# A change to a kernel

A Trainium2 kernel in raw Bass. Each change is traced through the code before it is run; then its result is given, and at the end why.

## The inputs

From the reference program:

~~~python
D_MODEL = 1024
BATCH = 1
SEQ = 1024
DEPTH = 1
CTX_LEN = 256
GRID_W = 64
EPS = 1e-6
N_MOD = 6
A_WIDTH = D_MODEL
A_GROUPS = 8
A_GROUP_DIM = A_WIDTH // A_GROUPS
A_CHUNK = 128
B_HEADS = 4
B_DK = D_MODEL // 2 // B_HEADS
B_DV = D_MODEL // B_HEADS
B_QK_WIDTH = B_HEADS * B_DK
B_V_WIDTH = B_HEADS * B_DV
GATE_RANK = 16
GATE_TEMP = 16.0
GLA_CHUNK = 64
D_FF = ((8 * D_MODEL // 3 + 255) // 256) * 256
IN_SIZES = (A_WIDTH, A_WIDTH, B_QK_WIDTH, B_QK_WIDTH, B_V_WIDTH, B_V_WIDTH,
            GATE_RANK, GATE_RANK, D_MODEL, D_MODEL)
_first_inputs = first_inputs
_narrow_inputs = first_inputs
LRU_WIDTH = D_MODEL
LRU_HEADS = 16
LRU_BLOCK = LRU_WIDTH // LRU_HEADS
CONV_WIDTH = 4
CONV_LEFT = 2
RGLRU_C = 8.0
N_DIR = 2
N_HEADS = 16
N_KV_HEADS = 4
HEAD_DIM = 64
GROUP = N_HEADS // N_KV_HEADS
WINDOW = 128
BLOCK = 128
D_FF_2 = ((8 * D_MODEL // 3 + 255) // 256) * 256
N_BRANCH = 2
Q_W = N_HEADS * HEAD_DIM
KV_W = N_KV_HEADS * HEAD_DIM
NEG_INF = -1e30
def setup_inputs(seed=0):
    out = dict(first_inputs(seed))
    for name, value in second_inputs(seed + 1).items():
        if name != "x":
            out[name + "_2"] = value
    return out
def setup_inputs(seed=0):
    import zlib
    import numpy as np
    out = dict(_drawn_inputs(seed))
    spreads = {}
    factors = {'b_alpha_f': 7.525,
     'b_alpha_b': 5.873,
     'b_gate_2': 33.739,
     'lru_ba_2': 61.502,
     'lru_bx_2': 42.102,
     'attn_sink_2': 8.0}
    for name, (base, spread) in spreads.items():
        noise = np.random.default_rng([zlib.crc32(name.encode()), seed]).standard_normal(out[name].shape)
        drawn = base * np.exp(spread * noise) if base else spread * noise
        out[name] = __import__('jax').numpy.asarray(drawn.astype(out[name].dtype))
    for name, factor in factors.items():
        out[name] = (out[name] * factor).astype(out[name].dtype)
    return out
~~~

## The kernel

This version passes the check below. Parts that the changes do not touch are left out, as marked.

~~~python
from contextlib import ExitStack
import numpy as np
import concourse.bass as bass
from concourse import mybir
F = mybir.dt.float32
R = mybir.dt.float32r
I32 = mybir.dt.int32
ALU = mybir.AluOpType
ACT = mybir.ActivationFunctionType
AX = mybir.AxisListType
T = 1024
TC = 256
# ... lines 13 to 16 left out
NT = 4
# ... lines 18 to 24 left out
    def up(self):
        self.n += 1
        self.ends[self.engine] = self.now()
        return self.sem, self.step
    def at(self, k):
        return self.sem, (self.base + k * self.step if k > 0 else 0)
    def now(self):
        return self.at(self.n)
class Plan:
    pass
# ... lines 35 to 37 left out
    def wait_ge(self, sem, value):
        if self.seen.get(id(sem), 0) < value:
            self.seen[id(sem)] = value
            self.engine.wait_ge(sem, value)
# ... lines 42 to 46 left out
        self.bank_free, self.mm, self.ev = [], None, None
        self.kind, self.dst, self.off, self.scale = "plain", None, 0, 1.0
        self.starts, self.turned_before, self.split_before = False, None, None
        self.slot, self.slot_free = 0, []
        self.vq, self.vq_free, self.tr, self.tc, self.turn_free = 0, [], None, None, []
def weight_order():
    order = [("al", 0)]
# ... lines 54 to 69 left out
    order = []
# ... lines 71 to 76 left out
def beside(n_fill, work, rate, due=0.0):
    order, at = [], 0
    for j in range(n_fill):
        order.append(("fill", j))
        due += rate
        while due >= 1:
            due -= 1
            if at < len(work):
                order.append(work[at])
                at += 1
    return order + work[at:]
def program(nc, D, out):
    pe, ac, dv, po, sp = nc.tensor, nc.scalar, nc.vector, nc.gpsimd, nc.sync
    PEW, ACW, DVW, POW, SPW = Waiter(pe), Waiter(ac), Waiter(dv), Waiter(po), Waiter(sp)
# ... lines 91 to 93 left out
    def sig(engine, name):
        if spare[engine]:
            return spare[engine].pop()
        step = 16 if engine in ("in", "out") else 1
        made["sems"] += 1
        return Sig(nc.alloc_semaphore(f"{engine}_{name}_{made['sems']}"), step, engine, ends)
    def retire(*sigs):
        for s in sigs:
            s.base, s.n, s.planned = s.base + s.n * s.step, 0, 0
            spare[s.engine].append(s)
    top = ExitStack()
    count = [0]
    def alloc(stack, shape, dt, name):
        count[0] += 1
        return stack.enter_context(nc.sbuf_tensor(f"s_{name}{count[0]}", shape, dt))
    def scratch(name, shape, dt=F):
        return nc.dram_tensor("d_" + name, shape, dt, kind="Internal").ap()
    XH = alloc(top, [128, 8, T], R, "xh")
    XL = alloc(top, [128, 8, T], R, "xl")
# ... lines 113 to 116 left out
    ACC = alloc(top, [128, T], F, "acc")
    RB = alloc(top, [128, T], F, "rb")
    ident = alloc(top, [128, 128], F, "ident")
    ones = alloc(top, [128, 128], F, "ones")
    MOD = alloc(top, [128, 48], F, "mod")
    MODC = alloc(top, [128, 16], F, "modc")
    VEC = alloc(top, [128, 240], F, "vec")
# ... lines 124 to 131 left out
    B = [top.enter_context(nc.psum_tensor(f"p_{i}", [128, 512], F)) for i in range(8)]
    V = {}
    at = 0
    for name, n in VECTORS:
        V[name] = at
        at += n
    def vec(name, m):
        return VEC[:, V[name] + m:V[name] + m + 1]
    w_in = [sig("in", f"weight_in{s}") for s in range(NS)]
    w_hi, w_lo = sig("ac", "weight_high"), sig("dv", "weight_low")
    mm = sig("pe", "product")
# ... lines 143 to 145 left out
    stored = [sig("out", f"stored{s}") for s in range(NT)]
    split_hi = sig("ac", "high_part")
    acown, dvown = sig("ac", "own"), sig("dv", "own")
# ... lines 149 to 153 left out
    slot_free = [[] for _ in range(NT)]
    ring = [0]
    written = {}
    XT = [None, None]
# ... lines 158 to 162 left out
        for _ in range(n):
# ... lines 164 to 166 left out
    order = weight_order()
# ... lines 168 to 199 left out
        p.mm = mm.at(more("mm"))
        return p
    def frees(p, engine):
        p.ev = (evA if engine == "A" else evD).at(more("ev" + engine))
        bank_free[p.bank] = [p.ev]
    def products_pe(jobs, mids=None):
        n, c = jobs[0].n, jobs[0].half * jobs[0].n
        H, L = jobs[0].x
        for k in range(8):
            if mids and k in mids:
                mids[k]()
            for t in jobs[0].ready[k]:
                PEW.wait_ge(*t)
            for p in jobs:
                w, o = p.i % NW, B[p.bank][:, 0:n]
                wh, wl = WH[:, w, k * 128:k * 128 + 128], WL[:, w, k * 128:k * 128 + 128]
                if k == 0:
                    for t in p.bank_free:
                        PEW.wait_ge(*t)
                    PEW.wait_ge(*w_hi.at(p.i + 1))
                    PEW.wait_ge(*w_lo.at(p.i + 1))
                pe.matmul(o, wh, H[:, k, c:c + n], start=(k == 0), stop=False)
                pe.matmul(o, wh, L[:, k, c:c + n], start=False, stop=False)
                last = pe.matmul(o, wl, H[:, k, c:c + n], start=False, stop=(k == 7))
                if k == 7:
                    last.then_inc(*mm.up())
# ... lines 226 to 235 left out
        slot_free[s] = [t]
        written.setdefault(key, []).append(t)
        written.setdefault(key[0], []).append(t)
    VF = [ACC[:, 0:512], ACC[:, 512:1024], RB[:, 0:512], RB[:, 512:1024]]
    def plan_fill(items, banks, turn_bank, parts, vf_free):
        jobs, turns, before, first_turn = [], 0, None, planned["tr"]
        def plan_turn(b):
            b.turn_free = bank_free[turn_bank]
            b.tr, b.tc = tr.at(more("tr")), tc.at(more("tc"))
            bank_free[turn_bank] = [b.tc]
            b.slot = take()
            b.slot_free = slot_free[b.slot]
            store_planned(b.slot, (b.key, b.m))
        for name, m, ctx, kind, dst, key, scale, off in items:
            ps = parts(ctx)
            for col, half, n, x, ready in ps:
                p = job(name, m, banks[len(jobs) % len(banks)], col, n, half, x, ready)
                frees(p, "D" if kind == "split" else "A")
                p.kind, p.dst, p.key, p.scale, p.off = kind, dst, key, scale, off
                p.starts = (col == ps[0][0])
                if before is not None and before.kind == "turned":
                    plan_turn(before)
                    p.turned_before = before
                p.split_before = before if before is not None and before.kind == "split" else None
                if kind == "split":
# ... lines 261 to 266 stand in the diff
                    p.vq = turns % 4
                    p.vq_free = vf_free if turns < 4 else [tr.at(first_turn + turns - 3)]
                    turns += 1
                else:
                    p.slot = take()
                    p.slot_free = slot_free[p.slot]
                    store_planned(p.slot, (key, m))
                jobs.append(p)
                before = p
            used[p.i] = p.mm
        return jobs
    def fill_pe(p, turn_bank):
        products_pe([p])
        b = p.turned_before
        if b:
            PEW.wait_ge(*b.ev)
# ... lines 283 to 285 left out
            for c in range(b.n // 128):
                last = pe.transpose(B[turn_bank][:, c * 128:c * 128 + 128], VF[b.vq][:, c * 128:c * 128 + 128], ident[:])
# ... lines 288 to 317 left out
        dv.scalar_tensor_tensor(out=TMP[:, p.slot2, 0:p.n].bitcast(R), in0=B[p.bank][:, 0:p.n], scalar=p.scale, in1=TMP[:, p.slot, 0:p.n],
                                op0=ALU.mult, op1=ALU.subtract).then_inc(*evD.up())
# ... lines 320 to 350 left out
    def ended(*outs):
        return [ends[e] for e in ("pe", "ac", "dv", "po") if e in ends] + [s.now() for s in outs]
    def stage0():
# ... lines 354 to 356 left out
        AD = alloc(p0, [128, 2, 2048], F, "ad")
# ... lines 358 to 362 left out
        ad_in = [sig("in", f"ad{k}") for k in range(2)]
        silu = sig("ac", "silu_c")
        ada = sig("pe", "ada")
        squares, added = sig("ac", "squares"), sig("dv", "squares_added")
# ... lines 367 to 380 left out
        which = {"c": 0, 0: 1, 1: 2}
# ... lines 382 to 518 left out
            dv.tensor_scalar(BG2[:, :], VEC[:, V["bg"] + 8:V["bg"] + 16], 0.5, None, ALU.mult).then_inc(*const.up())
# ... lines 520 to 574 left out
        DG = alloc(p1, [128, 2, 512], F, "dg")
        cmask = alloc(p1, [128, 512], F, "cmask")
        cb = alloc(p1, [128, 1024], F, "cb")
# ... lines 578 to 618 left out
        items = [("k", 3, True, "plain", dK, "k", 1.0, 0)]
        items += [("vv", m, True, "turned", dV, "v", 1.0, 0) for m in range(8)]
        items += [("q", m, False, "plain", dQ, "q", scale_q, TC) for m in range(4)]
        jobs = plan_fill(items, [0, 1, 2], 3, parts, [x_lo.at(24)])
        units = [(d, h, part) for d in range(2) for h in range(4) for part in range(3)]
        steps = beside(len(jobs), [("side", s) for s in range(33)], 1)
# ... lines 625 to 767 left out
        gone = ended(*d_out)
# ... lines 769 to 787 left out
        b_in, k_in, q_in, v_in, am_in = (sigs2("in", n) for n in ("gate", "key", "query", "value", "mask"))
# ... lines 789 to 797 left out
        parts = lambda ctx: [(TC, 0, 512, (XH, XL), XT[0]), (TC + 512, 1, 512, (XH, XL), XT[1])]
        old_banks = [list(t) for t in bank_free]
        items = [("v", m, False, "turned", dVm, "vm", 1.0, TC) for m in range(8)]
        items += [("u", m, False, "plain", dU, "u", 1.0, TC) for m in range(8)] + [("r", m, False, "plain", dR, "r", 1.0, TC) for m in range(8)]
        jobs = plan_fill(items, [0, 1], TB, parts, [tr.at(planned["tr"])])
# ... lines 803 to 811 left out
        work = a[:2]
        for x in range(2, len(a) + 2):
            work += ([a[x]] if x < len(a) else []) + ([b[x - 2]] if x - 2 < len(b) else [])
        steps = beside(len(jobs), [("scan", w) for w in work], 98 / 48)
# ... lines 816 to 822 left out
        last = {6: old_banks[6], 7: old_banks[7]}
# ... lines 824 to 1048 left out
        gone = ended()
# ... lines 1050 to 1070 left out
        biased, ready = sig("dv", "biased"), sig("dv", "mlp_out")
        squares, scaled = sig("ac", "head_squares"), sig("dv", "heads_scaled")
        parts = lambda ctx: [(TC, 0, 512, (XH, XL), XT[0]), (TC + 512, 1, 512, (XH, XL), XT[1])]
        mix_free = [bank_free[3], bank_free[4]]
        items = [("ga", m, False, "plain", dGA, "ga", 1.0, TC) for m in range(8)]
        items += [("gb", m, False, "plain", dGB, "gb", 1.0, TC) for m in range(8)]
        jobs = plan_fill(items, [0, 1], 2, parts, [])
        work = []
# ... lines 1079 to 1084 left out
        steps = beside(len(jobs), work, 57 / 30)
# ... lines 1086 to 1245 left out
        gone = ended(*mo_out)
# ... lines 1247 to 1252 left out
    sq, sumP, sumD = sig("ac", "square"), sig("po", "squares_summed"), sig("dv", "squares_summed")
# ... lines 1254 to 1260 left out
    def plan_square(m, h, src, total):
        s = Plan()
        s.m, s.h, s.src, s.sq = m, h, src, sq.due()
        s.slot = None
        s.sum = s.sq
        if m:
            s.slot, s.free = take_slot()
            s.sum = total.due()
            slot_free[s.slot] = [s.sum]
        return s
    def square_act(s, acc, free, scale=1.0):
        ACW.wait_ge(*s.src)
        c = slice(512 * s.h, 512 * s.h + 512)
        if s.slot is None:
            for t in free:
                ACW.wait_ge(*t)
            ac.activation(acc[:, c], RES[:, s.m, c], ACT.Square, scale=scale).then_inc(*sq.up())
        else:
            for t in s.free:
                ACW.wait_ge(*t)
            ac.activation(TMP[:, s.slot, :], RES[:, s.m, c], ACT.Square, scale=scale).then_inc(*sq.up())
    def square_pool(s, before):
        if s.slot is not None:
            a = ACC[:, 512 * s.h:512 * s.h + 512]
# ... lines 1285 to 1293 stand in the diff
    def columns_pe(acc, h, total, at):
        PEW.wait_ge(*total)
# ... lines 1296 to 1300 left out
    def diagonal_dve(o, r, ready):
        DVW.wait_ge(*ready)
        dv.tensor_tensor(o.rearrange("p (c t) -> p c t", c=4), ident[:, :].rearrange("p (o t) -> p o t", o=1).to_broadcast([128, 4, 128]),
                         r.rearrange("p (c o) -> p c o", o=1).to_broadcast([128, 4, 128]), ALU.mult).then_inc(*diag.up())
# ... lines 1305 to 1309 left out
    def sums_pe(c):
        columns_pe(ACC, c.h, c.total, 0)
        bank_free[6 + c.h] = [c.rooted]
# ... lines 1313 to 1356 left out
    def norm_dve(n, scale, shift, hook=None):
# ... lines 1358 to 1391 left out
        merged = sig("dv", "merged")
# ... lines 1393 to 1405 left out
        last = [wa[-2][2][1].mm, wa[-1][2][1].mm]
# ... lines 1407 to 1409 left out
        last = [wb[-2][2][1].mm, wb[-1][2][1].mm]
# ... lines 1411 to 1413 left out
        for pairs, key, src in ((wa, "ga", dGA), (wb, "gb", dGB)):
# ... lines 1415 to 1519 left out
        pairs = plan_pairs(name)
        arrived, squares, ready = [], {}, {}
# ... lines 1522 to 1532 left out
        s0 = plan_sums(0, squares[(7, 0)].sum)
# ... lines 1534 to 1612 left out
    def ffn(one, two, gate_first, gain, ready, late, acc_free, rb_scale, hooks):
        events, done, f_token, f_free = [], {}, {}, [None] * 4
        last_x = [None, None]
        sums, sums2 = {}, {}
# ... lines 1617 to 1683 left out
        def second_pe(e):
            for j in e.js:
                o = B[j.bank][:, :]
                for x, (i, t) in enumerate(zip(e.tiles, e.g)):
# ... lines 1688 to 1696 left out
                    last = pe.matmul(o, wl, xh, start=False, stop=(x == 1))
# ... lines 1698 to 1729 left out
        def dve_():
            hooks.start_dve()
            for e in events:
# ... lines 1733 to 1735 left out
                if e.kind == "first":
                    y, c = TMP[:, e.slot, :], slice(512 * e.h, 512 * e.h + 512)
                    DVW.wait_ge(*e.u.mm)
                    DVW.wait_ge(*e.g.ev)
                    dv.tensor_tensor(y, B[e.u.bank][:, :], y, ALU.mult).then_inc(*evD.up())
                    DVW.wait_ge(*e.hi)
                    dv.tensor_tensor(FL[:, e.s, c], y, FH[:, e.s, c].bitcast(F), ALU.subtract).then_inc(*f_lo.up())
                else:
                    for j in e.js:
                        y = RES[:, j.m, 512 * j.h:512 * j.h + 512]
                        DVW.wait_ge(*j.mm)
# ... lines 1747 to 1753 stand in the diff
        def pool_():
            for e in events:
                for j in (e.js if e.kind == "second" and e.last else []):
                    s = sums[(j.m, j.h)]
                    square_pool(s, sums[(j.m - 1, j.h)].sum if j.m else s.sq)
        hooks.sums, hooks.sums2 = sums, sums2
# ... lines 1760 to 1765 left out
        hooks.ended = ended()
# ... lines 1767 to 1825 left out
            dv.tensor_tensor(FN[:, :], VEC[:, V["fin1"]:V["fin1"] + 8], VEC[:, V["nm2"]:V["nm2"] + 8], ALU.mult).then_inc(*gains.up())
# ... lines 1827 to 1834 left out
                dv.scalar_tensor_tensor(out=x, in0=x, scalar=vec("fin1", i), in1=B[6 + h][:, :], op0=ALU.mult, op1=ALU.mult).then_inc(*scaled.up())
# ... lines 1836 to 1857 left out
        k.done = lambda: retire(gains, factors, scaled, *out2)
# ... lines 1859 to 1870 left out
            dv.scalar_tensor_tensor(out=x, in0=x, scalar=vec("nfin", i), in1=B[6 + h][:, :], op0=ALU.mult, op1=ALU.mult).then_inc(*scaled.up())
# ... lines 1872 to 1898 left out
    def stage5(k, gone):
# ... lines 1900 to 1911 left out
        parts = lambda which: halves if which == "both" else halves[:1]
        items = []
        for m in range(1, 8):
# ... lines 1915 to 1923 stand in the diff
        softplus, decay = sig("ac", "softplus"), sig("dv", "decay")
        padded, conv_read, conv = sig("dv", "padded"), sig("dv", "u_read"), sig("dv", "conv")
        b_hi, b_lo, u_hi, u_lo = sig("ac", "gate_weights_high"), sig("dv", "gate_weights_low"), sig("ac", "u_high"), sig("dv", "u_low")
        g_mm, gate = sig("pe", "gate_product"), sig("ac", "gate")
        z_gate, log_a, tanh, exp_a = sig("ac", "z_gate"), sig("dv", "log_decay"), sig("ac", "tanh"), sig("ac", "decay")
        gated, root, drive = sig("dv", "gated"), sig("ac", "beta_root"), sig("dv", "drive")
        gelu, scan, merged, m_out = sig("ac", "gelu"), sig("dv", "scan"), sig("dv", "merged"), sig("out", "merged")
        work = [[("load", 0)], [], [("conv_a", 0)], [("conv_b", 0)], []]
        for m in range(8):
            n = m + 1 if m < 7 else None
# ... lines 1934 to 1940 stand in the diff
        Ig = [RES[:, 4, :], RES[:, 5, :]]
# ... lines 1942 to 1955 stand in the diff
        def old_res(wait):
            for s in k.out2:
                wait(*s.at(2))
        def sp_():
# ... lines 1960 to 1962 left out
            SPW.wait_ge(*padded.at(1))
# ... lines 1964 to 2011 left out
        def lru_act(op):
# ... lines 2013 to 2021 left out
            elif op[0] == "gates":
# ... lines 2023 to 2026 left out
                for w in range(2):
                    for h in range(2):
                        n = 8 * m + 4 * d + 2 * w + h
                        ACW.wait_ge(*g_mm.at(n + 1))
                        ac.activation((Rg if w == 0 else Ig)[d][:, h * 512:h * 512 + 512], B[4 + n % 4][:, :], ACT.Sigmoid,
                                      bias=vec("lba" if w == 0 else "lbx", 8 * d + m)).then_inc(*gate.up())
# ... lines 2033 to 2088 left out
                dv.tensor_scalar(UC, UP[:, 0:T], vec("cw", 4 * m), None, ALU.mult).then_inc(*dvown.up())
                for c in (1, 2):
                    DVW.wait_ge(*dvown.now())
                    dv.scalar_tensor_tensor(out=UC, in0=UP[:, c:c + T], scalar=vec("cw", 4 * m + c), in1=UC, op0=ALU.mult, op1=ALU.add).then_inc(*dvown.up())
            elif op[0] == "conv_b":
                DVW.wait_ge(*dvown.now())
                dv.scalar_tensor_tensor(out=UC, in0=UP[:, 3:3 + T], scalar=vec("cw", 4 * m + 3), in1=UC, op0=ALU.mult, op1=ALU.add).then_inc(*conv_read.up())
                DVW.wait_ge(*conv_read.at(m + 1))
                dv.tensor_scalar(UC, UC, vec("cb", m), None, ALU.add).then_inc(*conv.up())
# ... lines 2098 to 2127 left out
        def dve_():
# ... lines 2129 to 2137 left out
            dv.tensor_tensor(s2, s2, s1, ALU.add).then_inc(*dvown.up())
            DVW.wait_ge(*dvown.now())
            dv.tensor_scalar(SPL[:, :], s2, -8.0, None, ALU.mult).then_inc(*decay.up())
            dv.memset(UP[:], 0.0).then_inc(*padded.up())
# ... lines 2142 to 2147 left out
        def pool_():
# ... lines 2149 to 2152 left out
            for what, w in steps:
                if what == "fill":
# ... lines 2155 to 2164 stand in the diff
        act_()
# ... lines 2166 to 2187 stand in the diff
        units = [(blk, pair, kv) for blk in range(8) for pair in range(2) for kv in range(2)]
        n_units = len(units)
# ... lines 2190 to 2199 stand in the diff
        ready = {"second": (TC + 512, 1, 512, (XH, XL), XT[1]), "new first": (TC, 0, 512, (XH, XL), new[0])}
        items = [("z1b", m, "second", "tanh", dZ1, "z1b", 1.0, TC) for m in range(8)]
# ... lines 2202 to 2208 stand in the diff
            steps += ([("unit", u)] if u >= 0 else []) + [("fill", j) for j in range(16) if places[j] == u]
        def span(u):
            blk = units[u][0]
            k0, k1 = max(0, blk - 1), min(8, blk + 2)
            return k0, (k1 - k0) * 128, (k0 - blk + 1) * 128
        def q_load(u):
            blk, pair, kv = units[u]
            for a in range(4):
                for t in written[("q2", 4 * pair + a)]:
                    POW.wait_ge(*t)
            POW.wait_ge(*sc_mm.at(4 * (u - 2)))
            for y, src in enumerate((dQh, dQl)):
                po.dma_start(QS[u % 3][64 * y:64 * y + 64, :, :],
                             src[4 * pair:4 * pair + 4, 64 * kv:64 * kv + 64, blk * 128:blk * 128 + 128].rearrange("a p t -> p a t")).then_inc(*q_in[u % 3].up())
        def gate_load(g):
            blk, pair = g // 2, g % 2
# ... lines 2225 to 2234 left out
        def sp_():
            for t in gone:
                SPW.wait_ge(*t)
            sp.dma_start(ADD[:], D["alibi"]).then_inc(*ad_in.up())
            for t in written["v2"]:
                SPW.wait_ge(*t)
            sp.dma_start(Vt[:, :, :], dV2.rearrange("c p f -> p c f")).then_inc(*v_in.up())
# ... lines 2242 to 2247 left out
        def scores_pe(u):
            blk, pair, kv = units[u]
            k0, n, a0 = span(u)
# ... lines 2251 to 2275 stand in the diff
            k0, n, a0 = span(2 * g)
            PEW.wait_ge(*copied.at(8 * g + 8))
            PEW.wait_ge(*v_in.at(1))
# ... lines 2279 to 2285 left out
            x.then_inc(*weighed.up())
# ... lines 2287 to 2297 left out
        def turn_act(u):
            k0, n, a0 = span(u)
            ACW.wait_ge(*weighed.at(u // 2))
            for a in range(4):
                ACW.wait_ge(*turned.at(4 * u + a + 1))
# ... lines 2303 to 2315 stand in the diff
            ACW.wait_ge(*merged.at(g + 1))
            ACW.wait_ge(*x_free[blk // 4])
            ac.activation(XH[:, 4 * pair:4 * pair + 4, blk * 128:blk * 128 + 128], ZB[g % 2], ACT.Copy).then_inc(*x_hi.up())
# ... lines 2319 to 2329 left out
                if u < n_units:
                    exps_act(u)
# ... lines 2332 to 2370 stand in the diff
            DVW.wait_ge(*zb_in[s].at(g // 2 + 1))
            dv.scalar_tensor_tensor(out=ZB[s], in0=ZB[s], scalar=1.0, in1=B[7][:, :].rearrange("p (a t) -> p a t", a=4), op0=ALU.add, op1=ALU.mult).then_inc(*gated.up())
            DVW.wait_ge(*gated.at(g + 1))
            DVW.wait_ge(*mb_in[s].at(g // 2 + 1))
            dv.tensor_tensor(ZB[s], ZB[s], MB[s], ALU.add).then_inc(*merged.up())
        def y_dve(g):
            blk, pair = g // 2, g % 2
            c = slice(blk * 128, blk * 128 + 128)
            DVW.wait_ge(*y_x[g][0])
            dv.tensor_tensor(XL[:, 4 * pair:4 * pair + 4, c], ZB[g % 2], XH[:, 4 * pair:4 * pair + 4, c].bitcast(F), ALU.subtract).then_inc(*x_lo.up())
# ... lines 2381 to 2412 stand in the diff
                elif u + 2 < n_units:
                    q_load(u + 2)
# ... lines 2415 to 2420 left out
        for b in (2, 3, 4):
            bank_free[b] = [biased.at(128)]
        bank_free[5] = bank_free[6] = [copied.at(128)]
# ... lines 2424 to 2430 stand in the diff
        gone = attended.gone
        pairs = []
# ... lines 2433 to 2443 left out
        ready, squares = {}, {}
# ... lines 2445 to 2453 left out
        for m in range(8):
            f = Plan()
# ... lines 2456 to 2462 stand in the diff
                j.q, j.lq_free, j.arrived = plan_gate(j.ev)
                ready[(j.m, 1)] = j.ev
                squares[(j.m, 1)] = plan_square(j.m, 1, j.ev, sumP)
        plan_after(pairs[0])
        s0 = plan_sums(0, squares[(7, 0)].sum)
# ... lines 2468 to 2477 left out
        def sp_():
# ... lines 2479 to 2486 left out
            for js in pairs:
                weights_sp(ahead(js[0].i, 2) + NS)
                for j in js:
# ... lines 2490 to 2496 stand in the diff
            for j in js:
                square_act(squares[(j.m, 1)], ACC, [])
# ... lines 2499 to 2512 left out
        def after_dve(js):
            for j in js:
                DVW.wait_ge(*j.mm)
                DVW.wait_ge(*j.arrived)
                dv.tensor_tensor(RES[:, j.m, 512:1024], B[j.bank][:, :], lq[:, j.q, :], ALU.add).then_inc(*evD.up())
        def dve_():
# ... lines 2519 to 2521 left out
            for f in first:
                DVW.wait_ge(*f.part)
# ... lines 2524 to 2529 stand in the diff
            after_dve(pairs[1])
            weights_dve(ahead(pairs[2][0].i, 2))
            norm_dve(n0, lambda i: vec("nf2", i), None, lambda: after_dve(pairs[2]))
            weights_dve(ahead(pairs[3][0].i, 2))
            after_dve(pairs[3])
# ... lines 2535 to 2544 stand in the diff
        dve_()
        pool_()
# ... lines 2547 to 2561 left out
    dU2, dG2, dZ0, dZ1, dM, dW2 = (scratch(n, [8, 128, T]) for n in ("u2", "g2", "z0", "z1", "mg", "wo2"))
    dQh, dQl, dKh, dKl = (scratch(n, [8 if n[0] == "q" else 2, 128, T], R) for n in ("q2h", "q2l", "k2h", "k2l"))
# ... lines 2564 to 2566 left out
    ctok, second, gone = stage0()
    gone = stage1(ctok, second, gone)
    pc.close()
    scanned, gone = stage2(gone)
    gone = stage3(scanned, gone)
# ... lines 2572 to 2577 left out
    ready, late = residual_stage("wo", lambda m: MOD[:, 16 + m:17 + m], D["xT"], None, lambda i: GS[:, 16 + i:17 + i], lambda i: MOD[:, 24 + i:25 + i], lq_free, ygone, [], [])
    k = between(ready)
# ... lines 2580 to 2588 stand in the diff
    ready, late = stage7(attended)
    k = at_the_end(ready)
    ffn("f12", "f22", True, lambda m: ones[:, 0:1], ready, late, late.acc_free, None, k)
    p4.close()
# ... lines 2593 to 2599 stand in the diff
           norm2_g, w_ffn_in, w_ffn_out, final_norm_g, norm_mix_g_2, w_in_2, b_gate_2, conv_w_2,
           conv_b_2, lru_lambda_2, lru_wa_2, lru_ba_2, lru_wx_2, lru_bx_2, attn_sink_2, w_out_2,
           norm_ffn_g_2, w_ffn_in_2, w_ffn_out_2, norm_final_g_2):
    def cols(v):
        return np.asarray(v).reshape(-1, 128).T
# ... lines 2605 to 2608 left out
    heads = np.array([h for a in range(2) for i in range(4) for h in (8 * a + i, 8 * a + 4 + i)])
    perm = (heads[:, None] * 64 + np.arange(64)).reshape(-1)
    D = {}
# ... lines 2612 to 2618 left out
    at = 0
# ... lines 2620 to 2649 left out
    bg = b_gate_2[0].reshape(2, 1024)[:, perm]
    parts = {
        "b_ada": cols(b_ada[0]), "n1": cols(norm1_g[0]), "n2": cols(norm2_g[0]),
        "b_al": np.concatenate([cols(b_alpha_f[0]), cols(b_alpha_b[0])], 1), "gn": cols(gla_norm_g[0]),
# ... lines 2654 to 2659 stand in the diff
    D["vec"] = np.ascontiguousarray(np.concatenate([v, np.zeros((128, 240 - v.shape[1]), f)], 1))
    D["ident"] = np.eye(128, dtype=f)
    cm = np.ones((128, 512), f)
    cm[:, ::64] = 0
    D["cmask"] = cm
    j, i = np.arange(128)[:, None], np.arange(128)[None]
    D["amask0"] = ((j // 64 == i // 64) & (j <= i)).astype(np.int32)
# ... lines 2667 to 2673 stand in the diff
    from concourse.bass_utils import run_bass_kernel_spmd
    D = layout(**{k: np.asarray(v) for k, v in inputs.items()})
# ... lines 2676 to 2682 left out
~~~

## The check

Each version is built for the chip and then run in the instruction-level simulator with its race detector on. The run must end, and the outputs must be finite and agree with the reference within bounds. A version can fail by a data race, a semaphore race, a deadlock, NaN or inf, wrong values, a read of memory that it has not written, or a refusal by the build. The simulator fills memory that was never written with NaN and refuses most reads of bytes that still belong to an earlier tile.

## Change 1, to the kernel above

~~~diff
--- before.py
+++ after.py
@@ -261,6 +261,7 @@
                     p.hi = split_hi.due()
                     p.slot, p.slot_free = take_slot()
                     store_planned(p.slot, (key, m))
+                    slot_free[p.slot].append(p.ev)
                     p.slot2, p.slot2_free = take_slot()
                     store_planned(p.slot2, (key, m))
                 elif kind == "turned":
@@ -1285,9 +1286,9 @@
             POW.wait_ge(*s.sq)
             POW.wait_ge(*before)
             po.tensor_tensor(a, a, TMP[:, s.slot, :], ALU.add).then_inc(*sumP.up())
-    def square_dve(s, before):
+    def square_dve(s, before, acc):
         if s.slot is not None:
-            a = RB[:, 512 * s.h:512 * s.h + 512]
+            a = acc[:, 512 * s.h:512 * s.h + 512]
             DVW.wait_ge(*s.sq)
             DVW.wait_ge(*before)
             dv.tensor_tensor(a, a, TMP[:, s.slot, :], ALU.add).then_inc(*sumD.up())
@@ -1747,7 +1748,7 @@
                         DVW.wait_ge(*j.before)
                         dv.scalar_tensor_tensor(out=y, in0=B[j.bank][:, :], scalar=gain(j.m), in1=y, op0=ALU.mult, op1=ALU.add).then_inc(*evD.up())
                         if e.last and rb_scale:
-                            square_dve(sums2[(j.m, j.h)], sums2[(j.m - 1, j.h)].sum if j.m else sums2[(j.m, j.h)].sq)
+                            square_dve(sums2[(j.m, j.h)], sums2[(j.m - 1, j.h)].sum if j.m else sums2[(j.m, j.h)].sq, RB)
                         if e.last and j.h == 1 and j.m in hooks.dve:
                             hooks.dve[j.m]()
                 weights(weights_dve, e, True)
@@ -1915,9 +1916,9 @@
             items += [("u2", m, "both", "plain", dU2, "u2", 1.0, TC), ("g2", m, "both", "plain", dG2, "g2", 1.0, TC), ("z0", m, "both", "plain", dZ0, "z0", 1.0, TC)]
         items += [("k2", m, "both", "split", (dKh, dKl), "k2", 1.0, TC) for m in range(2)]
         items += [("v2", m, "both", "turned", dV2, "v2", 1.0, TC) for m in range(2)]
-        items += [("q2", m, "both", "split", (dQh, dQl), "q2", 0.125, TC) for m in range(8)]
+        items += [("q2", m, "both", "split", (dQh, dQl), "q2", vec("qs", m), TC) for m in range(8)]
         items += [("z1", m, "first", "tanh", dZ1, "z1", 1.0, TC) for m in range(8)]
-        jobs = plan_fill(items, [0, 1], 2, parts, [k.n[1].x[7][1]])
+        jobs = plan_fill(items, [0, 1, 3], 2, parts, [k.n[1].x[7][1]])
         k.last_first_half = jobs[-1].mm
         gate_free = {4: bank_free[4], 5: bank_free[5], 6: [k.c[0].input[7]], 7: [k.c[1].input[7]]}
         up_in, bd_in, gl_in, z0_in = (sig("in", n) for n in ("u", "gate_weights", "g", "z0"))
@@ -1934,7 +1935,7 @@
             work += [[("gates", m, 0)], [("gates", m, 1)]]
             for front, back in (("load", "decay"), (None, "gated"), ("conv_a", "drive"), ("conv_b", "scan"), (None, "merge")):
                 work.append(([(front, n)] if front and n else []) + [(back, m)])
-        steps = beside(len(jobs), [("lru", w) for w in work], len(work) / len(jobs))
+        steps = beside(len(jobs), [("lru", w) for w in work], len(work) / (len(jobs) - 3))
         p5 = ExitStack()
         UCs, HH, SQ = [RES[:, 0, :], RES[:, 1, :]], RES[:, 6, :], RES[:, 7, :]
         Rg = [RES[:, 2, :], RES[:, 3, :]]
@@ -1942,14 +1943,14 @@
         UP = alloc(p5, [128, T + 3], F, "up")
         UH = alloc(p5, [128, T], R, "uh")
         UL = alloc(p5, [128, T], R, "ul")
-        GL = alloc(p5, [128, T], F, "gl")
-        Z0 = alloc(p5, [128, T], F, "z0")
         BD = alloc(p5, [128, 512], F, "bd")
         BH = alloc(p5, [128, 512], R, "bh")
         BL = alloc(p5, [128, 512], R, "bl")
+        GL = alloc(p5, [128, T], F, "gl")
+        Z0 = alloc(p5, [128, T], F, "z0")
+        tm = alloc(p5, [128, 4, T], F, "tm")
         SPL = alloc(p5, [128, 16], F, "spl")
         s12 = alloc(p5, [128, 2, 16], F, "s12")
-        tm = alloc(p5, [128, 4, T], F, "tm")
         lam = VEC[:, V["lam"]:V["lam"] + 16]
         s1, s2 = s12[:, 0, :], s12[:, 1, :]
         bounds = (0, 512, 1024)
@@ -2155,10 +2156,17 @@
                     fill_pool(jobs[w])
                     continue
                 for op in w:
-                    if op[0] == "merge":
-                        POW.wait_ge(*merged.at(op[1] + 1))
-                        po.dma_start(dM[op[1]], HH).then_inc(*m_out.up())
-                        written.setdefault("mg", []).append(m_out.now())
+                    if op[0] == "merge" and op[1] < 7:
+                        store_merged(op[1])
+        def store_merged(m):
+            POW.wait_ge(*merged.at(m + 1))
+            po.dma_start(dM[m], HH).then_inc(*m_out.up())
+            written.setdefault("mg", []).append(m_out.now())
+        last = Plan()
+        last.store = lambda: store_merged(7)
+        last.merged, last.m_out, last.stored = merged, m_out, m_out.at(8)
+        last.tiles_free = [g_mm.at(64), conv_read.at(8), b_lo.at(8)]
+        last.products = k.last_first_half
         pool_()
         sp_()
         pe_()
@@ -2166,22 +2174,25 @@
         dve_()
         for b in range(4, 8):
             bank_free[b] = [gate.at(60 + b - 3)]
-        gone = ended(m_out)
+        last.gone = ended() + [last.stored]
         retire(up_in, bd_in, gl_in, z0_in, softplus, decay, padded, conv_read, conv, b_hi, b_lo, u_hi, u_lo, g_mm, gate, z_gate, log_a, tanh, exp_a,
-               gated, root, drive, gelu, scan, merged, m_out)
+               gated, root, drive, gelu, scan)
         k.done()
         p5.close()
-        return gone
-    def stage6(first_half_done, gone):
+        return last
+    def stage6(before):
+        gone = before.gone
         p6 = ExitStack()
         PT = [alloc(p6, [128, 4, 3, 128], F, "pt") for _ in range(2)]
         PR = [alloc(p6, [128, 4, 384], F, "pr") for _ in range(3)]
+        mn_, es_, dn_ = ([alloc(p6, [128, 4], F, n) for _ in range(2)] for n in ("mn", "es", "dn"))
+        NSINK = alloc(p6, [128, 16], F, "ns")
+        alloc(p6, [128, 472], F, "unused")
+        KK = [[alloc(p6, [128, T], R, n) for n in ("k1", "k2")] for _ in range(4)]
         Vt = alloc(p6, [128, 8, 256], F, "vt")
+        ADD = alloc(p6, [128, 384], F, "ad")
+        alloc(p6, [128, 256], F, "unused")
         QS = [alloc(p6, [128, 4, 128], R, "qs") for _ in range(3)]
-        DG = [alloc(p6, [128, 4, 128], F, "dg") for _ in range(2)]
-        ADD = alloc(p6, [128, 384], F, "ad")
-        mx_, es_, dn_ = ([alloc(p6, [128, 4], F, n) for _ in range(2)] for n in ("mx", "es", "dn"))
-        K1, K2 = (alloc(p6, [128, 4, T], R, n) for n in ("k1", "k2"))
         ZB = [ACC[:, 512 * s:512 * s + 512].rearrange("p (a t) -> p a t", a=4) for s in range(2)]
         MB = [RB[:, 512 * s:512 * s + 512].rearrange("p (a t) -> p a t", a=4) for s in range(2)]
         slopes = [float(2.0 ** (-8.0 * (h + 1) / 16)) for h in range(16)]
@@ -2190,10 +2201,10 @@
         key_in, q_in = [sig("out", f"keys{x}") for x in range(4)], [sig("out", f"queries{x}") for x in range(3)]
         zb_in, mb_in = [sig("in", f"z1_{s}") for s in range(2)], [sig("in", f"merged{s}") for s in range(2)]
         v_in, ad_in = sig("in", "values"), sig("in", "alibi")
-        padded = sig("dv", "keys_padded")
+        padded, negated = sig("dv", "keys_padded"), sig("dv", "sinks_negated")
         sc_mm, biased = sig("pe", "scores"), sig("dv", "biased")
-        sink_d, neg_max, exps = sig("dv", "sink_shifted"), sig("dv", "maximum"), sig("ac", "exponentials")
-        inverse, turned, copied, weighed = sig("dv", "inverse"), sig("pe", "weights_turned"), sig("ac", "weights_copied"), sig("pe", "weighed")
+        sink_d, exps = sig("dv", "sink_shifted"), sig("ac", "exponentials")
+        divided, turned, copied, weighed = sig("dv", "inverse"), sig("pe", "weights_turned"), sig("ac", "weights_copied"), sig("pe", "weighed")
         gated, merged = sig("dv", "gated"), sig("dv", "merged")
         y_x = [x_tokens(1)[0] for g in range(16)]
         new = [[y_x[8 * h + 6 + k // 4] for k in range(8)] for h in range(2)]
@@ -2202,7 +2213,7 @@
         items += [("wo2", m, "new first", "plain", dW2, "wo2", 1.0, TC) for m in range(8)]
         sc_free, turn_free, out_free = {b: bank_free[b] for b in (2, 3, 4)}, {b: bank_free[b] for b in (5, 6)}, bank_free[7]
         jobs = plan_fill(items, [0, 1], 2, lambda which: [ready[which]], [])
-        x_free = [first_half_done, jobs[7].mm]
+        x_free = [before.products, jobs[7].mm]
         places = [-1, -1, 0, 1, 2, 4, 7, 10] + [20, 22, 25, 28, 31, 32, 33, 34]
         steps = []
         for u in range(-1, n_units + 4):
@@ -2251,25 +2262,25 @@
             x = 2 * pair + kv
             PEW.wait_ge(*q_in[u % 3].at(2 * (u // 3) + 2))
             PEW.wait_ge(*key_in[x].at(3))
-            PEW.wait_ge(*padded.at(1))
+            PEW.wait_ge(*padded.at(x + 1))
             for a in range(4):
                 i = 4 * u + a
                 b = 2 + i % 3
                 for t in (sc_free[b] if i < 3 else [biased.at(i - 2)]):
                     PEW.wait_ge(*t)
                 q, c = QS[u % 3][:, a, :], slice(k0 * 128, k0 * 128 + n)
-                pe.matmul(B[b][:, 0:n], q, K1[:, x, c], start=True, stop=False)
-                pe.matmul(B[b][:, 0:n], q, K2[:, x, c], start=False, stop=True).then_inc(*sc_mm.up())
+                pe.matmul(B[b][:, 0:n], q, KK[x][0][:, c], start=True, stop=False)
+                pe.matmul(B[b][:, 0:n], q, KK[x][1][:, c], start=False, stop=True).then_inc(*sc_mm.up())
         def turn_pe(u):
             k0, n, a0 = span(u)
-            PEW.wait_ge(*inverse.at(u + 1))
             for a in range(4):
                 i = 4 * u + a
                 b = 5 + a % 2
+                PEW.wait_ge(*divided.at(i + 1))
                 for t in (turn_free[b] if i < 2 else [copied.at(i - 1)]):
                     PEW.wait_ge(*t)
                 for c in range(n // 128):
-                    x = pe.matmul(B[b][:, c * 128:c * 128 + 128], PR[u % 3][:, a, c * 128:c * 128 + 128], DG[u % 2][:, a, :], start=True, stop=True)
+                    x = pe.transpose(B[b][:, c * 128:c * 128 + 128], PR[u % 3][:, a, c * 128:c * 128 + 128], ident[:])
                 x.then_inc(*turned.up())
         def weigh_pe(g):
             blk, pair = g // 2, g % 2
@@ -2303,13 +2314,12 @@
                 ac.activation(PT[u % 2][:, a, 0:n // 128, :], B[5 + a % 2][:, 0:n].rearrange("p (c t) -> p c t", t=128), ACT.Copy).then_inc(*copied.up())
         def exps_act(u):
             k0, n, a0 = span(u)
-            P, mx, es, dn = PR[u % 3], mx_[u % 2], es_[u % 2], dn_[u % 2]
+            P, mn, es, dn = PR[u % 3], mn_[u % 2], es_[u % 2], dn_[u % 2]
             ACW.wait_ge(*sink_d.at(u + 1))
             ac.activation(es[:, :], es[:, :], ACT.Exp)
-            ACW.wait_ge(*neg_max.at(u + 1))
-            ACW.wait_ge(*inverse.at(u - 1))
+            ACW.wait_ge(*divided.at(4 * (u - 1)))
             for a in range(4):
-                x = ac.activation(P[:, a, 0:n], P[:, a, 0:n], ACT.Exp, bias=mx[:, a:a + 1], accum_out=dn[:, a:a + 1])
+                x = ac.activation(P[:, a, 0:n], P[:, a, 0:n], ACT.Exp, bias=mn[:, a:a + 1], scale=-1.0, accum_out=dn[:, a:a + 1])
             x.then_inc(*exps.up())
         def y_act(g):
             blk, pair = g // 2, g % 2
@@ -2332,39 +2342,30 @@
         def scores_dve(u):
             blk, pair, kv = units[u]
             k0, n, a0 = span(u)
+            mn, es = mn_[u % 2], es_[u % 2]
+            c = 8 * pair + 4 * kv
             DVW.wait_ge(*ad_in.at(1))
+            DVW.wait_ge(*negated.at(1))
             DVW.wait_ge(*turned.at(4 * (u - 2)))
+            DVW.wait_ge(*exps.at(u - 1))
             for a in range(4):
                 i = 4 * u + a
                 DVW.wait_ge(*sc_mm.at(i + 1))
-                dv.scalar_tensor_tensor(out=PR[u % 3][:, a, 0:n], in0=ADD[:, a0:a0 + n], scalar=-slopes[4 * (2 * pair + kv) + a], in1=B[2 + i % 3][:, 0:n],
-                                        op0=ALU.mult, op1=ALU.add).then_inc(*biased.up())
-        def exps_dve(u):
-            blk, pair, kv = units[u]
+                dv.tensor_tensor_reduce(out=PR[u % 3][:, a, 0:n], in0=B[2 + i % 3][:, 0:n], in1=ADD[:, a0:a0 + n], scale=-slopes[c + a],
+                                        scalar=NSINK[:, c + a:c + a + 1], op0=ALU.add, op1=ALU.min, accum_out=mn[:, a:a + 1]).then_inc(*biased.up())
+            DVW.wait_ge(*biased.at(4 * u + 4))
+            DVW.wait_ge(*divided.at(4 * (u - 1)))
+            dv.tensor_tensor(es[:, :], VEC[:, V["sink"] + c:V["sink"] + c + 4], mn[:, :], ALU.add).then_inc(*sink_d.up())
+        def divide_dve(u):
             k0, n, a0 = span(u)
-            P, mx, es = PR[u % 3], mx_[u % 2], es_[u % 2]
-            c = V["sink"] + 8 * pair + 4 * kv
-            sink = VEC[:, c:c + 4]
-            DVW.wait_ge(*biased.at(4 * u + 4))
-            DVW.wait_ge(*exps.at(u - 1))
-            dv.tensor_reduce(mx[:, :], P[:, :, 0:n], AX.X, ALU.max).then_inc(*dvown.up())
-            DVW.wait_ge(*dvown.now())
-            dv.tensor_tensor(mx[:, :], mx[:, :], sink, ALU.max).then_inc(*dvown.up())
-            DVW.wait_ge(*dvown.now())
-            DVW.wait_ge(*inverse.at(u - 1))
-            dv.tensor_tensor(es[:, :], sink, mx[:, :], ALU.subtract).then_inc(*sink_d.up())
-            DVW.wait_ge(*sink_d.at(u + 1))
-            dv.tensor_scalar(mx[:, :], mx[:, :], -1.0, None, ALU.mult).then_inc(*neg_max.up())
-        def inverse_dve(u):
-            es, dn = es_[u % 2], dn_[u % 2]
+            P, es, dn = PR[u % 3], es_[u % 2], dn_[u % 2]
             DVW.wait_ge(*exps.at(u + 1))
             dv.tensor_tensor(dn[:, :], dn[:, :], es[:, :], ALU.add).then_inc(*dvown.up())
             DVW.wait_ge(*dvown.now())
             dv.reciprocal(dn[:, :], dn[:, :]).then_inc(*dvown.up())
             DVW.wait_ge(*dvown.now())
-            DVW.wait_ge(*turned.at(4 * (u - 1)))
-            dv.scalar_tensor_tensor(out=DG[u % 2][:, :, :], in0=ident[:, :].rearrange("p (o t) -> p o t", o=1).to_broadcast([128, 4, 128]), scalar=0.5,
-                                    in1=dn[:, :].rearrange("p (c o) -> p c o", o=1).to_broadcast([128, 4, 128]), op0=ALU.mult, op1=ALU.mult).then_inc(*inverse.up())
+            for a in range(4):
+                dv.tensor_scalar(P[:, a, 0:n], P[:, a, 0:n], dn[:, a:a + 1], 0.5, ALU.mult, ALU.mult).then_inc(*divided.up())
         def gate_dve(g):
             s = g % 2
             DVW.wait_ge(*weighed.at(g + 1))
@@ -2381,32 +2382,39 @@
         def dve_():
             for t in gone:
                 DVW.wait_ge(*t)
-            dv.memset(K2[64:128, :, :].bitcast(F), 0.0).then_inc(*padded.up())
+            for x in range(4):
+                dv.memset(KK[x][1][64:128, :].bitcast(F), 0.0).then_inc(*padded.up())
+            dv.tensor_scalar(NSINK[:, :], VEC[:, V["sink"]:V["sink"] + 16], -1.0, None, ALU.mult).then_inc(*negated.up())
             for what, u in steps:
                 if what == "fill":
                     fill_dve(jobs[u], 2)
                     continue
                 if u < n_units:
                     scores_dve(u)
-                    exps_dve(u)
                 if 1 <= u <= n_units:
-                    inverse_dve(u - 1)
+                    divide_dve(u - 1)
                 if u >= 4 and u % 2 == 0 and u // 2 - 2 < 16:
                     gate_dve(u // 2 - 2)
                 if u >= 5 and u % 2 == 1:
                     y_dve((u - 5) // 2)
+        def key_load(x):
+            for t in written[("k2", x // 2)]:
+                POW.wait_ge(*t)
+            c = slice(64 * (x % 2), 64 * (x % 2) + 64)
+            for y in range(2):
+                po.dma_start(KK[x][0][64 * y:64 * y + 64, :], dKh[x // 2][c, :]).then_inc(*key_in[x].up())
+            po.dma_start(KK[x][1][0:64, :], dKl[x // 2][c, :]).then_inc(*key_in[x].up())
         def pool_():
+            for t in before.tiles_free:
+                POW.wait_ge(*t)
+            for x in range(2):
+                q_load(x)
+                key_load(x)
+            before.store()
             for t in gone:
                 POW.wait_ge(*t)
-            for x in range(4):
-                for t in written[("k2", x // 2)]:
-                    POW.wait_ge(*t)
-                c = slice(64 * (x % 2), 64 * (x % 2) + 64)
-                for y in range(2):
-                    po.dma_start(K1[64 * y:64 * y + 64, x, :], dKh[x // 2][c, :]).then_inc(*key_in[x].up())
-                po.dma_start(K2[0:64, x, :], dKl[x // 2][c, :]).then_inc(*key_in[x].up())
-                if x < 2:
-                    q_load(x)
+            for x in (2, 3):
+                key_load(x)
             for what, u in steps:
                 if what == "fill":
                     fill_pool(jobs[u])
@@ -2424,7 +2432,8 @@
         bank_free[7] = [gated.at(16)]
         done = Plan()
         done.gone, done.scores, done.y0 = ended(), sc_mm.at(128), jobs[-1].mm
-        retire(*key_in, *q_in, *zb_in, *mb_in, v_in, ad_in, padded, sc_mm, biased, sink_d, neg_max, exps, inverse, turned, copied, weighed, gated, merged)
+        retire(*key_in, *q_in, *zb_in, *mb_in, v_in, ad_in, padded, negated, sc_mm, biased, sink_d, exps, divided, turned, copied, weighed, gated, merged,
+               before.merged, before.m_out)
         p6.close()
         return done
     def stage7(attended):
@@ -2456,7 +2465,7 @@
             f.m, f.part, f.done = m, part_in[m % 4].due(), summed.due()
             f.q, f.free, f.arrived = plan_gate(f.done)
             ready[(m, 0)] = f.done
-            squares[(m, 0)] = plan_square(m, 0, f.done, sumP)
+            squares[(m, 0)] = plan_square(m, 0, f.done, sumD)
             first.append(f)
         def plan_after(js):
             for j in js:
@@ -2490,7 +2499,7 @@
                     residual_sp(j.q, j.lq_free, j.m, 1)
         def pe_():
             products_pe(pairs[0])
-            products_pe(pairs[1], {4: lambda: sums_pe(s0)})
+            products_pe(pairs[1], {6: lambda: sums_pe(s0)})
             products_pe(pairs[2], {4: lambda: spread_pe(0, DIA[:, 0, :], s0.diag, n0.q[7])})
             products_pe(pairs[3])
         def after_act(js):
@@ -2524,6 +2533,9 @@
                 DVW.wait_ge(*f.arrived)
                 y = RES[:, f.m, 0:512]
                 dv.tensor_tensor(y, y, lq[:, f.q, :], ALU.add).then_inc(*summed.up())
+                if f.m:
+                    square_dve(squares[(f.m - 1, 0)], squares[(max(f.m - 2, 0), 0)].sum, ACC)
+            square_dve(squares[(7, 0)], squares[(6, 0)].sum, ACC)
             after_dve(pairs[0])
             sums_dve(s0, DIA[:, 0, :], [])
             weights_dve(ahead(pairs[1][0].i, 2))
@@ -2535,10 +2547,9 @@
         def pool_():
             for t in gone:
                 POW.wait_ge(*t)
-            order = [(m, 0) for m in range(8)] + [(m, 1) for m in range(8)]
-            for m, h in order:
-                s = squares[(m, h)]
-                square_pool(s, squares[(m - 1, h)].sum if m else s.sq)
+            for m in range(8):
+                s = squares[(m, 1)]
+                square_pool(s, squares[(m - 1, 1)].sum if m else s.sq)
         sp_()
         pe_()
         act_()
@@ -2580,9 +2591,9 @@
     ffn("f1", "f2", False, lambda m: MOD[:, 40 + m:41 + m], ready, late, late.acc_free, lambda m: vec("fin1", m), k)
     gone = k.ended
     p4.close()
-    gone = stage5(k, gone)
+    recurrent = stage5(k, gone)
     res_memory.close()
-    attended = stage6(k.last_first_half, gone)
+    attended = stage6(recurrent)
     RES = alloc(res_memory, [128, 8, T], F, "res")
     p4 = ExitStack()
     lq, FH, FL, DIA = tail_memory(p4)
@@ -2593,7 +2604,7 @@
     res_memory.close()
     top.close()
 VECTORS = [("b_ada", 48), ("n1", 8), ("n2", 8), ("b_al", 8), ("gn", 8), ("nm2", 8), ("lam", 16), ("lba", 16), ("lbx", 16),
-           ("cw", 32), ("cb", 8), ("bg", 16), ("sink", 16), ("nf2", 8), ("nfin", 8), ("fin1", 8)]
+           ("cw", 32), ("cb", 8), ("bg", 16), ("sink", 16), ("nf2", 8), ("nfin", 8), ("fin1", 8), ("qs", 8)]
 assert sum(n for _, n in VECTORS) <= 240
 def layout(x, c, ctx, c_ctx, w_ada, b_ada, norm1_g, w_in, ln_v_g, ln_v_b, w_spatial, b_spatial,
            w_alpha_f, b_alpha_f, w_alpha_b, b_alpha_b, gla_norm_g, w_branch_a, w_branch_b, w_out,
@@ -2654,6 +2665,7 @@
         "nm2": None, "lam": cols(lru_lambda_2[0][:, perm]), "lba": cols(lru_ba_2[0][:, perm]), "lbx": cols(lru_bx_2[0][:, perm]),
         "cw": conv_w_2[0][:, perm].reshape(4, 8, 128).transpose(2, 1, 0).reshape(128, 32), "cb": cols(conv_b_2[0][perm]),
         "bg": cols(bg), "sink": np.broadcast_to(attn_sink_2[0], (128, 16)), "nf2": cols(norm_ffn_g_2[0]), "nfin": cols(norm_final_g_2), "fin1": cols(final_norm_g),
+        "qs": cols(np.repeat(0.125 * 2.0 ** (0.5 * (heads + 1)), 64).astype(f)),
     }
     parts["nm2"] = cols(norm_mix_g_2[0])
     v = np.concatenate([parts[n] for n, _ in VECTORS], 1)
@@ -2667,7 +2679,7 @@
     D["amask1"] = ((j // 64 == i // 64) & (j >= i)).astype(np.int32)
     s = np.arange(384)[None]
     dist = np.abs(j + 128 - s)
-    D["alibi"] = np.where(dist <= 128, dist, 1e34).astype(f)
+    D["alibi"] = np.where(dist <= 128, -dist, -1e34).astype(f)
     return D
 def kernel(**inputs):
     import concourse.bacc as bacc
~~~

### Trace

1. Hunks in order.
   - `plan_fill` appends `p.ev` to the free list of a split job's first TMP slot.
   - `square_dve` takes its accumulator; the ffn call passes RB.
   - Stage 5: q2 scale becomes `vec("qs", m)`, fill banks become 0, 1, 3, the `beside` rate rises, and the p5 tiles are reordered.
   - The merge store for m=7 moves into a closure, `m_out` and `merged` stay unretired, and a Plan is returned.
   - Stage 6: new p6 layout (KK, NSINK, two "unused" tiles, no DG), `tensor_tensor_reduce`, `divided` and `negated` signals, transpose by `ident`, early key and query loads.
   - Stage 7: first-half squares go to the vector engine on `sumD`; the mid key goes 4 to 6.
   - Layout: `qs` is added to VECTORS, and alibi is negated.

2. Split slot. `store_planned(p.slot, ...)` is followed by the append of `p.ev`. Is that token this job's own vector step? `frees(p, "D" if kind == "split" else "A")` runs earlier in the same pass, so yes. The vector op reads `TMP[:, p.slot, 0:p.n]` and increments evD, so the slot's next user waits for both store and read. This only adds order, and the job's own use comes first.

3. VECTORS width: 48 + five 8s = 88, three 16s = 136, cw 168, cb 176, bg 192, sink 208, nf2 216, nfin 224, fin1 232, qs 240. The assert allows 240, and a zero-width pad concatenates. `cols` of 1024 values gives [128,8], and `heads` is defined above `parts`.

4. Do scale and slope agree per head? The q tile for unit (pair, kv) row a is `dQh[4*pair+a, 64*kv:...]`, position 2(4·pair+a)+kv in `heads`, which is head 8·pair+4·kv+a. The slope index is c+a = 8·pair+4·kv+a. The scale 0.125·2^(0.5(h+1)) is 0.125/slope. Then (score/slope − dist)·(−slope) = −(score − slope·dist), and the minimum with −sink gives mn = −max. `scale=-1.0, bias=mn` yields exp(score−max), and es = sink + mn. Masked entries become +slope·1e34, finite, and exp gives 0. The algebra holds if scale is applied before the min, as the keywords suggest; the Trainium skill does not say.

5. Operands. The reduce has one PSUM and one SBUF input, and fp32 outputs. PSUM's page in the Trainium skill permits one PSUM tensor input and does not count pointer scalars. For q2, the scalar on the vector side is a [128,1] SBUF operand. The scalar-engine half of the split is left out; ACTIVATE accepts a per-partition scale per the ScalarE page, though the printed code does not show the call.

6. Unit recurrences. Step u emits `scores_dve(u)`, then `divide_dve(u-1)`.
   - u=0: every wait on a prior unit is zero.
   - u=2: `turned.at(0)` is free, `exps.at(1)` covers unit 0 (mn[0], es[0]), and `divided.at(4)` covers unit 0, whose four increments were emitted in step 1.
   - u=3: PR[0] again, `turned.at(4)` covers unit 0's transposes.
   - u=31: `divided.at(120)` covers units 0 to 29; unit 30 is divided just after.

   The scalar engine's `divided.at(4*(u-1))` protects dn of u−2. After the last trip biased stands at 128, matching `biased.at(128)`. The new early `exps.at(u-1)` asks for a unit two steps back, so it does not depend on the current unit's scores.

7. Is the same-engine read of mn ordered? `DVW.wait_ge(*biased.at(4 * u + 4))` precedes the es add. The reciprocal's result is waited through `dvown.now()` before it serves as a pointer scalar. P written by exp is covered by `exps.at(u+1)`. The removed DG takes its wait `turned.at(4*(u-1))` with it, and P reuse is held by `turned.at(4*(u-2))`.

8. Transposes. `PEW.wait_ge(*divided.at(i + 1))` precedes the read of row a. `pe.transpose(..., ident[:])` with fp32 input and fp32 PSUM matches the form in `fill_pe`. The factor 0.5 moved into `tensor_scalar`. Sound.

9. Memory of the early loads. By bare sizes from RES base: PT 0–12288, PR 12288–30720, six small tiles 96 bytes to 30816, NSINK to 30880, 1888 unused bytes to 32768, RES's size. By the same sizes KK[0] and KK[1] cover p5 offsets 0–16384. In p5, by bare sizes: UP 0–4108, UH to 8204, UL to 12300, BD to 14348, BH to 16396, BL to 18444, GL beyond. So by these sizes the early writes reach UP, UH, UL, BD, BH, and a pad of some tens of bytes would add only BL.

10. Are those finished? `tiles_free = [g_mm.at(64), conv_read.at(8), b_lo.at(8)]`. The gates index n = 8m+4d+2w+h, so 64 products is all of them, covering UH, UL, BH, BL. `conv_b` increments conv_read after the last UP read, once per m. BD's low-part reader is b_lo; its lines are left out, but the final products depend on it. The tokens are formed before `retire`, and later reuse of those semaphores stays on the same engine with rising counts.

11. QS, by the same sizes: Vt takes 32768–40960, ADD to 42496, unused to 43520. p5 ends at 43020+192 = 43212. So counted, QS starts at 43520, clear of p5. Older p4 data there is long dead before the q2 stores that `q_load` waits for.

12. HH is RES row 6, bytes 24576–28672, which is PR[2]. Could unit 2's biased write overtake the m=7 store? `last.gone = ended() + [last.stored]` with `m_out.at(8)`, and `dve_` waits every token of gone. The GpSimd queue issues the store before its own gone wait, so there is no cycle. `written["mg"]` gets its eighth token late, yet SP waits gone as well and GpSimd waits it after the store. Both semaphores are retired only at the end of stage 6.

13. KK zeros: memsets write partitions 64–127 after gone, DMAs write 0–63. PE waits `key_in[x].at(3)` (48, three full DMAs) and `padded.at(x + 1)`. All 128 rows are written before reading.

14. Bank 3 in stage 5: gates use 4–7 and turns use 2. `bank_free` carries the bank's prior user; that assignment is left out. Stage 6 takes `bank_free[3]` afterwards for scores.

15. Stage 7. sumD is planned for m=1..7 in order. The vector loop at f.m=1 skips (no slot), f.m=2 adds square 1 with before = square 0's sq, and f.m=7 adds square 6; the trailing call adds square 7. Slots: four in the ring, square 5 needs sumD of square 1, emitted after summed 2; no cycle there. GpSimd adds only ACC's second half, so the halves are disjoint. `sums_pe` at k=6 needs sumD 7, which precedes `after_dve(pairs[0])`. The scalar-engine order in `act_` is left out.

16. Space: by bare sizes p6 needs 82432 bytes against 83552 before, so it shrinks.

17. No fault was found. The riskiest new access is the key load over p5 tiles before gone, closed by `for t in before.tiles_free`. Residual doubt lies in `tensor_tensor_reduce` semantics, the unseen scaled copy and unseen `act_` order. The forecast is a pass.

Verdict before the run: it passes the check (chance of passing: 79 in 100).

### Result

The version passed the check. It also gave the right result on a Trainium2 chip.

## Why change 1 passed

A near version failed with a data race:

~~~text
RaceCondition: Single-core race (core 0)
WRITE(s_tmp6) without proper synchronization with prior op READ(s_tmp6) which is DVE instruction #1456, but this WRITE is only synchronized with DVE instructions through #1454.
Prior Instruction I-19656 : DVE TensorScalarPtr wait:S[out_stored3_15]>=688 out=[dt.float32r@s_tmp6_set+1536:[[2048, 128], [1, 512]]] in=[dt.float32@p_0_set:[[512, 128], [1, 512]], 1, dt.float32@s_tmp6_set+1024:[[2048, 128], [1, 512]]] op0=AluOpType.mult reverse0=False op1=AluOpType.subtract reverse1=False apply_transpose=False is_tensor_scalar_addr=False is_scalar_tensor_tensor=True is_tensor_tensor_scan=False negate_second_output=False  update:S[dv_bank_taken_7]++1
[cut]
~~~

From that version to this one:

~~~diff
--- before.py
+++ after.py
@@ -262,4 +262,5 @@
                     p.slot, p.slot_free = take_slot()
                     store_planned(p.slot, (key, m))
+                    slot_free[p.slot].append(p.ev)
                     p.slot2, p.slot2_free = take_slot()
                     store_planned(p.slot2, (key, m))
~~~

The easiest place to break was the split fill in stage 5. Each split job takes two TMP slots out of four, so in a run of split jobs the job two later takes the same pair again. The kernel before change 1 rotated `[0, 1]`: that later job also used the same bank, and its product waited for the earlier job's `p.ev` through `bank_free`. With `[0, 1, 3]` it uses another bank, and that indirect order is gone. The store's completion, recorded by `store_planned(p.slot, (key, m))`, does not cover the vector engine's own read of `in1=TMP[:, p.slot, 0:p.n]`. The line `slot_free[p.slot].append(p.ev)` puts that read into the slot's free list.

The near version differs only by that line. Its message names the read: DVE #1456, subtracting, input at `s_tmp6_set+1024` and output at +1536, which at 512 elements each are slots 2 and 3. The overwriting instruction is synchronized with DVE only through #1454. It is not named; likely it is the high-part write of the split job two later, whose code is left out. The rule, a slot is free only after its last reader, comes from the code and the message.

The trace in hindsight. The forecast was right, but the deciding risk was only half reached. Step 2 traced the appended token and said it covers store and read; it stopped at "this only adds order" and never asked whether the wait had become necessary. Step 14 looked at bank 3 for bank users alone, not for the TMP order that the two-bank rotation had supplied. Step 17 therefore named the key load as riskiest. The pass settles the doubts on `tensor_tensor_reduce` in steps 4 and 17, the scaled q2 copy in step 5 and, in the simulator and for this result, the unseen scalar-engine order in step 15. Steps 5, 10, 14 and 15 rested partly on left-out lines, and step 11's "long dead" on a guess.

To carry over. When a change lengthens a PSUM bank rotation, check whether the old bank wait also protected reads of scratch slots that recycle at the shorter period. A slot that something besides its store reads then needs its next writer ordered after that read too, for instance by naming that reader in its free list and not only its store.
